# A change to a kernel

A Trainium2 kernel in Tile. Each change is traced through the code before it is run; then its result is given, and at the end why.

## The inputs

From the reference program:

~~~python
D_MODEL = 1024
BATCH = 1
SEQ = 512
DEPTH = 4
N_MIXERS = 3
N_MLA_LAYERS = (DEPTH + 2) // 3
N_SWA_LAYERS = (DEPTH + 1) // 3
N_FOX_LAYERS = DEPTH // 3
BLOCK = 128
NEG_INF = -1e30
RMS_EPS = 1e-6
LN_EPS = 1e-5
DEEPNORM_ALPHA = (2 * DEPTH) ** 0.25
DEEPNORM_BETA = (8 * DEPTH) ** -0.25
MLA_HEADS = 16
MLA_NOPE_DIM = 64
MLA_ROPE_DIM = 32
MLA_V_DIM = 64
MLA_Q_RANK = 384
MLA_KV_RANK = 256
ROPE_THETA = 10000.0
MLA_WIDTH = MLA_HEADS * MLA_V_DIM
MLA_IN = MLA_Q_RANK + MLA_KV_RANK + MLA_ROPE_DIM + MLA_WIDTH
SWA_Q_HEADS = 16
SWA_KV_HEADS = 4
SWA_GROUP = SWA_Q_HEADS // SWA_KV_HEADS
SWA_HEAD_DIM = 64
WINDOW = 128
SWA_WIDTH = SWA_Q_HEADS * SWA_HEAD_DIM
SWA_KV_WIDTH = SWA_KV_HEADS * SWA_HEAD_DIM
SWA_IN = 2 * SWA_WIDTH + 2 * SWA_KV_WIDTH
FOX_HEADS = 16
FOX_HEAD_DIM = 64
FOX_WIDTH = FOX_HEADS * FOX_HEAD_DIM
FOX_IN = 4 * FOX_WIDTH + FOX_HEADS
kernel_name = "hybrid_mla_swa_fox_deepnorm"
_drawn_inputs = setup_inputs
def setup_inputs(seed: int = 0) -> dict:
    key = jax.random.key(seed)
    ks = jax.random.split(key, 16)
    def nrm(k, shape, scale):
        return jax.random.normal(k, shape, jnp.float32) * scale
    return {
        "x": nrm(ks[0], (BATCH, SEQ, D_MODEL), 1.0),
        "ln_g": 1.0 + nrm(ks[1], (DEPTH, D_MODEL), 0.02),
        "ln_b": nrm(ks[2], (DEPTH, D_MODEL), 0.02),
        "mla_w_in": nrm(ks[3], (N_MLA_LAYERS, D_MODEL, MLA_IN), D_MODEL ** -0.5),
        "mla_q_norm": 1.0 + nrm(ks[4], (N_MLA_LAYERS, MLA_Q_RANK), 0.02),
        "mla_w_q_up": nrm(ks[5], (N_MLA_LAYERS, MLA_Q_RANK, MLA_HEADS * (MLA_NOPE_DIM + MLA_ROPE_DIM)), MLA_Q_RANK ** -0.5),
        "mla_kv_norm": 1.0 + nrm(ks[6], (N_MLA_LAYERS, MLA_KV_RANK), 0.02),
        "mla_w_kv_up": nrm(ks[7], (N_MLA_LAYERS, MLA_KV_RANK, MLA_HEADS * (MLA_NOPE_DIM + MLA_V_DIM)), MLA_KV_RANK ** -0.5),
        "mla_w_out": nrm(ks[8], (N_MLA_LAYERS, MLA_WIDTH, D_MODEL), DEEPNORM_BETA * MLA_WIDTH ** -0.5),
        "swa_w_in": nrm(ks[9], (N_SWA_LAYERS, D_MODEL, SWA_IN), D_MODEL ** -0.5),
        "swa_sinks": nrm(ks[10], (N_SWA_LAYERS, SWA_Q_HEADS), 0.5),
        "swa_w_out": nrm(ks[11], (N_SWA_LAYERS, SWA_WIDTH, D_MODEL), DEEPNORM_BETA * SWA_WIDTH ** -0.5),
        "fox_w_in": nrm(ks[12], (N_FOX_LAYERS, D_MODEL, FOX_IN), D_MODEL ** -0.5),
        "fox_b_f": jax.random.uniform(ks[13], (N_FOX_LAYERS, FOX_HEADS), jnp.float32, 1.0, 4.0),
        "fox_w_out": nrm(ks[14], (N_FOX_LAYERS, FOX_WIDTH, D_MODEL), DEEPNORM_BETA * FOX_WIDTH ** -0.5),
    }
def setup_inputs(seed=0):
    import zlib
    import numpy as np
    out = dict(_drawn_inputs(seed))
    spreads = {}
    factors = {'mla_q_norm': 8.0, 'mla_kv_norm': 8.0, 'swa_sinks': 8.0, 'fox_b_f': 2.877}
    for name, (base, spread) in spreads.items():
        noise = np.random.default_rng([zlib.crc32(name.encode()), seed]).standard_normal(out[name].shape)
        drawn = base * np.exp(spread * noise) if base else spread * noise
        out[name] = jnp.asarray(drawn.astype(out[name].dtype))
    for name, factor in factors.items():
        out[name] = (out[name] * factor).astype(out[name].dtype)
    return out
~~~

## The kernel

This version passes the check below.

~~~python
import math
from contextlib import ExitStack
from itertools import chain, islice
import numpy as np
import concourse.bass as bass
import concourse.tile as tile
from concourse import mybir
from concourse._compat import with_exitstack
from concourse.masks import make_identity
F32 = mybir.dt.float32
F32R = mybir.dt.float32r
AF = mybir.ActivationFunctionType
ALU = mybir.AluOpType
PSUM = bass.MemoryType.PSUM
DRAM = bass.MemoryType.DRAM
D = 1024
S = 512
NT = S // 128
DEPTH = 4
H = 16
NP = H // 2
ALPHA = float((2 * DEPTH) ** 0.25)
LN_EPS = 1e-5
RMS_EPS = 1e-6
QR, KR = 384, 256
NEG = 1e30
DVE_LO = "OT"
SUB = 1024
T_ORDER = (((0, 0), (0, 1)), ((1, 0), (1, 1)), ((0, 2), (1, 2)), ((2, 0), (2, 1)), ((0, 3), (1, 3)), ((2, 2), (2, 3)))
FOX_FIRST = (("K", 0), ("Q", 0), ("G", 0), ("K", 1), ("Q", 1), ("G", 1))
FOX_REST = (("Q", 2), ("K", 2), ("V", 1), ("Q", 3), ("K", 3), ("G", 2), ("Q", 4), ("K", 4), ("V", 2), ("G", 3), ("Q", 5), ("K", 5),
            ("G", 4), ("Q", 6), ("K", 6), ("G", 5), ("V", 3), ("Q", 7), ("K", 7), ("G", 6), ("G", 7))
def layer_units(kind):
    u = []
    if kind == 0:
        for t in range(3):
            u += [("T", t, 0, SUB), ("T", t, 1, SUB)]
        def V(qd):
            return [("V", qd, 0, 512)]
        u += [("G", 0, 0, SUB), ("G", 1, 0, SUB), ("QK", 0, 0, SUB)] + V(0)
        for p in range(NP - 1):
            u.append(("QK", p + 1, 0, SUB))
            if p % 2:
                u += V((p + 1) // 2)
            if p + 2 < NP:
                u.append(("G", p + 2, 0, SUB))
    elif kind == 1:
        u += [("V", 0, 0, SUB), ("V", 0, 1, SUB), ("K", 0, 0, SUB), ("K", 1, 0, SUB), ("Q", 0, 0, SUB), ("G", 0, 0, SUB),
              ("Q", 1, 0, SUB)]
        for p in range(NP - 1):
            u.append(("G", p + 1, 0, SUB))
            if p + 2 < NP:
                u.append(("Q", p + 2, 0, SUB))
    else:
        u += [("V", 0, 0, SUB), ("V", 0, 1, SUB), ("F", 0, 0, SUB)]
        for n, a in FOX_FIRST + FOX_REST:
            u += [(n, a, 0, SUB), (n, a, 1, SUB)] if n == "V" else [(n, a, 0, SUB)]
    for t in range(2):
        u += [("O", t, s, SUB) for s in range(4)]
    return u
def all_units():
    out = []
    off = 0
    for layer in range(DEPTH):
        for (n, a, b, c) in layer_units(layer % 3):
            out.append(((layer, n, a, b), off, c))
            off += 128 * c
    return out, off
def pack_weights(inp):
    units, total = all_units()
    flat = np.zeros((total,), np.float32)
    def kblk(w, lo=0, hi=None):
        k = w.shape[0] // 128
        return w.reshape(k, 128, w.shape[1])[lo:hi].transpose(1, 0, 2).reshape(128, -1)
    for (layer, n, a, b), off, c in units:
        kind, j = layer % 3, layer // 3
        if kind == 0:
            w_in, w_out = inp["mla_w_in"][j], inp["mla_w_out"][j]
            if n == "T":
                ro = QR + KR
                kr = w_in[:, ro:ro + 32]
                ks = np.concatenate([kr[:, 16:], kr[:, :16]], 1)
                w = np.concatenate([w_in[:, :ro], kr, kr, ks, ks], 1)[:, a * 256:(a + 1) * 256]
                v = kblk(w, 4 * b, 4 * b + 4)
            elif n == "QK":
                wq = inp["mla_w_q_up"][j]
                wk = inp["mla_w_kv_up"][j].reshape(KR, H, 128)[:, 2 * a:2 * a + 2, :64].reshape(KR, 128)
                parts = []
                for h in (2 * a, 2 * a + 1):
                    wh = wq[:, h * 96:(h + 1) * 96]
                    nope, r1, r2 = wh[:, :64], wh[:, 64:80], wh[:, 80:96]
                    cols = [nope, r1, r2, r2, r1] if h % 2 == 0 else [r1, r2, r2, r1, nope]
                    parts.append(kblk(np.concatenate(cols, 1)))
                v = np.concatenate(parts + [kblk(wk)], 1)
            elif n == "V":
                wv = inp["mla_w_kv_up"][j].reshape(KR, H, 128)[:, 4 * a:4 * a + 4, 64:].reshape(KR, 256)
                v = kblk(wv)
            elif n == "G":
                g0 = QR + KR + 32
                v = kblk(w_in[:, g0 + a * 128:g0 + (a + 1) * 128])
        elif kind == 1:
            w_in, w_out = inp["swa_w_in"][j], inp["swa_w_out"][j]
            if n == "V":
                v = kblk(w_in[:, 1280:1536], 4 * b, 4 * b + 4)
            elif n in ("K", "Q", "G"):
                g0 = {"Q": 0, "K": 1024, "G": 1536}[n]
                v = kblk(w_in[:, g0 + a * 128:g0 + (a + 1) * 128])
        else:
            w_in, w_out = inp["fox_w_in"][j], inp["fox_w_out"][j]
            if n == "V":
                v = kblk(w_in[:, 2048 + a * 256:2048 + (a + 1) * 256], 4 * b, 4 * b + 4)
            elif n in ("K", "Q", "G", "F"):
                g0 = {"Q": 0, "K": 1024, "F": 3072, "G": 3088}[n]
                v = kblk(w_in[:, g0 + a * 128:g0 + (a + 1) * 128])
        if n == "O":
            v = kblk(w_out[:, a * 512:(a + 1) * 512], 2 * b, 2 * b + 2)
        flat[off:off + 128 * c] = v.reshape(-1)
    return flat
def shape_consts():
    mask = np.zeros((128, S), np.float32)
    r = np.arange(128)
    mask[:, S - 128:] = np.where(r[None, :] <= r[:, None], 0.0, NEG)
    inv = (np.float32(10000.0) ** (-np.arange(0, 32, 2, dtype=np.float32) / np.float32(32))).astype(np.float32)
    ang = np.arange(S, dtype=np.float32)[:, None] * inv[None, :]
    cos, sin = np.cos(ang).astype(np.float32), np.sin(ang).astype(np.float32)
    c0 = -(96.0 ** -0.5)
    rope = np.concatenate([cos.T, cos.T, -sin.T, sin.T], 0) * c0
    nope = np.full((64, S), c0)
    cs = np.stack([np.concatenate([nope, rope], 0), np.concatenate([rope, nope], 0)], 1).astype(np.float32)
    cc = np.concatenate([cos] * 4, 1)
    ss = np.concatenate([-sin, sin] * 2, 1)
    krt = np.stack([cc, ss], 1).reshape(NT, 128, 2, 64).transpose(1, 0, 2, 3).astype(np.float32)
    slopes = 2.0 ** (-8.0 * np.arange(1, H + 1, dtype=np.float32) / H)
    dist = (r[:, None] + 128 - np.arange(256)[None, :]).astype(np.float32)
    ok = (dist >= 0) & (dist < 128)
    ali = np.where(ok[None], slopes[:, None, None].astype(np.float32) * dist[None], NEG).astype(np.float32)
    return {
        "mask": mask,
        "cs": np.ascontiguousarray(cs),
        "krt": np.ascontiguousarray(krt),
        "alibi": np.ascontiguousarray(ali.transpose(1, 0, 2)),
    }
class Net:
    def __init__(self, ctx, tc, t):
        self.tc, self.nc, self.t = tc, tc.nc, t
        nc = self.nc
        pool = lambda name, bufs, **k: ctx.enter_context(tc.tile_pool(name=name, bufs=bufs, **k))
        self.const = pool("const", 1)
        self.p_xT = pool("xT", 1)
        self.p_vo = pool("vo", 5)
        self.p_wr = pool("wr", 3)
        self.p_wh = pool("wh", 8)
        self.p_qk = pool("qk", 2)
        self.p_kk = pool("kk", 4)
        self.p_pt = pool("pt", 3)
        self.p_p = pool("p", 2)
        self.p_g = pool("g", 4)
        self.p_o = pool("o", 2)
        self.p_hc = pool("hc", 1)
        self.p_cq = pool("cq", 1)
        self.p_s = pool("s", 6)
        self.p_st = pool("st", 2)
        self.ps_p = pool("ps_p", 3, space=PSUM)
        self.ps_s = pool("ps_s", 2, space=PSUM)
        self.ps_t = pool("ps_t", 2, space=PSUM)
        self.ps_o = pool("ps_o", 1, space=PSUM)
        self.dram = pool("dr", 1, space=DRAM)
        units, _ = all_units()
        self.units = units
        self.index = {u[0]: i for i, u in enumerate(units)}
        self.split_done = 0
        self.raw_done = 0
        self.raw, self.wh = {}, {}
        self.n = 0
        self.layer = 0
        self.tail_of = 0
        self.hold = len(units)
        self.pending = []
        self.x_dram = self.dram.tile([NT, 128, D], F32, tag="xd", name="xd")
        self.c_dram = self.dram.tile([H, S], F32, tag="cd", name="cd")
        self.ident = self.const.tile([128, 128], F32, tag="ident", name="ident")
        make_identity(nc, self.ident)
        self.half = self.const.tile([128, 8], F32, tag="half", name="half")
        nc.vector.memset(self.half[:], -0.5)
    def nm(self, s):
        self.n += 1
        return f"{s}_{self.n}"
    def load_consts(self):
        nc, t = self.nc, self.t
        self.mask = self.const.tile([128, S], F32, tag="mask", name="mask")
        nc.sync.dma_start(self.mask[:], t["mask"])
        self.cs = self.const.tile([128, 2, S], F32, tag="cs", name="cs")
        nc.sync.dma_start(self.cs[:], t["cs"])
        self.gain = self.const.tile([128, 2, 5], F32, tag="gain", name="gain")
        nc.sync.dma_start(self.gain[:], t["gain"])
        self.sink = self.const.tile([128, H], F32, tag="sink", name="sink")
        nc.sync.dma_start(self.sink[:], t["sinks"][0:1, :].to_broadcast([128, H]))
        self.nsink = self.const.tile([128, H], F32, tag="nsink", name="nsink")
        nc.vector.tensor_scalar(self.nsink[:], self.sink[:], -1.0, None, op0=ALU.mult)
        self.bf = self.const.tile([H, 1], F32, tag="bf", name="bf")
        nc.sync.dma_start(self.bf[:], t["bf"])
    def _raw(self, i):
        while self.raw_done <= i and self.raw_done < len(self.units):
            k = self.raw_done
            _, off, c = self.units[k]
            r = self.p_wr.tile([128, SUB], F32, tag="wr", name=self.nm("wr"))
            self.nc.sync.dma_start(r[:, :c], self.t["w"][off:off + 128 * c].rearrange("(p n) -> p n", p=128))
            self.raw[k] = r
            self.raw_done += 1
    def _wtile(self, k):
        layer, name, a, b = self.units[k][0]
        if (name == "T" or (name == "V" and layer % 3)) and a == 0:
            pool, tag = ((self.p_qk, "qk"), (self.p_pt, "PT"))[b]
        elif name == "O" and a == 1 and b < 2:
            if b == 0:
                self.cq_w = self.p_cq.tile([128, 4, SUB], F32R, tag="cq", name=self.nm("wo"))
            return [self.cq_w[:, 2 * b + i, :] for i in range(2)]
        else:
            pool, tag = self.p_wh, "wh"
        return [pool.tile([128, SUB], F32R, tag=tag, name=self.nm("w")) for _ in range(2)]
    def _split(self, i):
        nc = self.nc
        while self.split_done <= i and self.split_done < len(self.units):
            k = self.split_done
            u = self.units[k][0]
            if u[0] > self.layer or (u[1] == "O" and u[2] == 1 and u[0] >= self.tail_of):
                return
            c = self.units[k][2]
            self._raw(k)
            w = self._wtile(k)
            r = self.raw.pop(k)
            nc.scalar.copy(w[0][:, :c], r[:, :c])
            eng = nc.vector if self.units[k][0][1] in DVE_LO else nc.gpsimd
            for a in range(0, c, 512):
                b = min(a + 512, c)
                eng.tensor_tensor(w[1][:, a:b], r[:, a:b], w[0][:, a:b].bitcast(F32), op=ALU.subtract)
            self.wh[k] = w
            self.split_done += 1
            self._raw(k + 2)
    def W(self, *key):
        i = self.index[key]
        self._split(max(i, min(i + 3, self.hold)))
        return self.wh[i]
    def mm(self, out, l, r, start, stop):
        self.nc.tensor.matmul(out, l, r, start=start, stop=stop)
    def lo(self, out, src, hi, eng=None):
        (eng or self.nc.vector).tensor_tensor(out, src, hi.bitcast(F32), op=ALU.subtract)
    def bank(self):
        return self.ps_p.tile([128, 512], F32, tag="pp", name=self.nm("pp"))
    def tproj_steps(self, w, off, nk, xh, xl, done, per=4):
        seq = [(0, 0, k) for k in range(nk)] + [(0, 1, k) for k in range(nk)] + [(1, 0, k) for k in range(nk)]
        w = w()
        ps = self.bank()
        for i, (wi, xi, k) in enumerate(seq):
            self.mm(ps[:], w[wi][:, off + k * 128:off + (k + 1) * 128], (xl if xi else xh)(k), i == 0, i == len(seq) - 1)
            if i % per == per - 1 and i + 1 < len(seq):
                yield
        done(ps)
        yield
    def xproj(self, key, done):
        return self.tproj_steps(lambda: self.W(*key), 0, 8, self.xh, self.xl, done)
    def run(self, *gens):
        for g in gens:
            for _ in g:
                pass
    def tokproj_steps(self, out, ws, n, lhs, tb, ks, start, stop, per=8):
        seq = [(k, a, b) for k in ks for (a, b) in ((0, 0), (1, 0), (0, 1))]
        for i, (k, a, b) in enumerate(seq):
            w, off = ws(k)
            self.mm(out, lhs(k, a, tb), w[b][:, off:off + n], start and i == 0, stop and i == len(seq) - 1)
            if i % per == per - 1:
                yield
    def x_transposes(self, xt, tb):
        nc = self.nc
        for g in range(2):
            ps = self.ps_t.tile([128, 512], F32, tag="pt", name=self.nm("pxt"))
            for k in range(4):
                c = (4 * g + k) * 128
                v = ps[:, k * 128:(k + 1) * 128]
                nc.tensor.transpose(v, xt[:, c:c + 128], self.ident[:])
            src = ps[:].rearrange("p (k n) -> p k n", n=128)
            hi = self.xT[:, 0, 4 * g:4 * g + 4, tb * 128:(tb + 1) * 128]
            lo = self.xT[:, 1, 4 * g:4 * g + 4, tb * 128:(tb + 1) * 128]
            nc.scalar.copy(hi, src)
            self.lo(lo, src, hi)
    def xh(self, k):
        return self.xT[:, 0, k, :]
    def xl(self, k):
        return self.xT[:, 1, k, :]
    def xblk(self, k, a, tb):
        return self.xT[:, a, k, tb * 128:(tb + 1) * 128]
    def gate_fin(self, ps):
        nc = self.nc
        g = self.p_g.tile([128, S], F32, tag="g", name=self.nm("g"))
        nc.scalar.activation(g[:], ps[:], AF.Tanh, scale=0.5)
        nc.vector.scalar_tensor_tensor(g[:], in0=g[:], scalar=1.0, in1=ps[:], op0=ALU.add, op1=ALU.mult)
        return g
    def gate(self, key, store, p):
        def done(ps):
            store[p] = self.gate_fin(ps)
        return self.xproj(key, done)
    def v_fin(self, v2, ps, tb):
        nc = self.nc
        src = ps.rearrange("p (h d) -> p h d", d=64)
        nc.scalar.activation(v2[:, tb, :, 0:64], src, AF.Copy, scale=0.5)
        nc.vector.scalar_tensor_tensor(v2[:, tb, :, 64:128], in0=src, scalar=0.5, in1=v2[:, tb, :, 0:64].bitcast(F32),
                                       op0=ALU.mult, op1=ALU.subtract)
    def vproj(self, keys, nk, lhs, store, qd, tbs=range(NT)):
        per = 4 if len(keys) == 2 else nk
        ps = None
        for tb in tbs:
            if tb == NT - 1:
                self.flush()
            ws = [self.W(*k) for k in keys]
            if qd not in store:
                store[qd] = self.p_vo.tile([128, NT, 4, 128], F32R, tag="vo", name=self.nm("v"))
            if tb % 2 == 0:
                ps = self.bank()
            out = ps[:, tb % 2 * 256:tb % 2 * 256 + 256]
            yield from self.tokproj_steps(out, lambda k: (ws[k // per], (k % per) * 256), 256, lhs, tb, range(nk), True, True,
                                            8 if nk == 8 else 6)
            self.v_fin(store[qd], out, tb)
        yield
    def softmax_tail(self, Ps, m, sums, h, sink=None):
        nc = self.nc
        if sink is not None:
            nc.vector.tensor_scalar(m[:], m[:], self.nsink[:, h:h + 1], None, op0=ALU.min)
        for v, c in Ps:
            nc.scalar.activation(v, v, AF.Exp, bias=m[:, c:c + 1], scale=-1.0, accum_out=sums[:, c:c + 1])
        if sink is not None:
            es = self.p_s.tile([128, NT], F32, tag="es", name=self.nm("es"))
            nc.scalar.activation(es[:], m[:], AF.Exp, bias=self.sink[:, h:h + 1], scale=1.0)
            nc.vector.tensor_tensor(sums[:], sums[:], es[:], op=ALU.add)
        rs = self.p_s.tile([128, NT], F32, tag="rs", name=self.nm("rs"))
        nc.vector.reciprocal(rs[:], sums[:])
        for v, c in Ps:
            if c == NT - 1:
                nc.scalar.activation(v, v, AF.Copy, scale=rs[:, c:c + 1])
            else:
                nc.gpsimd.tensor_tensor(v, v, rs[:, c:c + 1].to_broadcast([128, v.shape[1]]), op=ALU.mult)
    def ptile(self, qb):
        return self.p_p.tile([128, 128 * (qb + 1)], F32, tag=f"P{qb}", name=self.nm("P"))
    def attn_s(self, h, st):
        env = {}
        def step(qb):
            if qb == 0:
                env["passes"] = st["passes"](h)
                env["bias"] = st["bias"](h)
                env["m"] = self.p_s.tile([128, NT], F32, tag="m", name=self.nm("m"))
                env["P"] = []
            n = 128 * (qb + 1)
            ps = self.ps_s.tile([128, 512], F32, tag="ss", name=self.nm("ss"))
            for i, (q, k) in enumerate(env["passes"]):
                self.mm(ps[:, :n], q[:, qb * 128:(qb + 1) * 128], k[:, :n], i == 0, i == len(env["passes"]) - 1)
            P = self.ptile(qb)
            env["bias"](qb, ps, P, env["m"])
            env["P"].append((P[:, :n], qb))
            if qb == NT - 1:
                sums = self.p_s.tile([128, NT], F32, tag="sm", name=self.nm("sm"))
                self.softmax_tail(env["P"], env["m"], sums, h)
                st["P"][h] = env["P"]
        return [lambda qb=qb: step(qb) for qb in range(NT)]
    CAUSAL_BANKS = ((0,), (1,), (2, 3))
    def pt_evac(self, ps, n):
        nc = self.nc
        pt = self.p_pt.tile([128, 2, 512], F32R, tag="PT", name=self.nm("PT"))
        nc.scalar.copy(pt[:, 0, :n], ps[:, :n])
        self.lo(pt[:, 1, :n], ps[:, :n], pt[:, 0, :n])
        return pt
    def attn_t(self, h, st):
        nc = self.nc
        def step(kbs):
            Ps = [v for v, _ in st["P"][h]]
            ps = self.ps_t.tile([128, 512], F32, tag="pt", name=self.nm("ptt"))
            c, locs = 0, []
            for kb in kbs:
                locs.append((kb, c))
                for qb in range(kb, NT):
                    nc.tensor.transpose(ps[:, c:c + 128], Ps[qb][:, kb * 128:(kb + 1) * 128], self.ident[:])
                    c += 128
            pt = self.pt_evac(ps, c)
            for kb, c0 in locs:
                st["PT"].setdefault(h, []).append((pt, c0, kb * 128, (NT - kb) * 128, kb))
        return [lambda k=k: step(k) for k in self.CAUSAL_BANKS]
    def attn_pv(self, h, st):
        nc = self.nc
        v2 = st["v2"](h)
        o_ps = self.ps_o.tile([128, 512], F32, tag="oo", name=self.nm("oo"))
        items = st["PT"].pop(h)
        nmm = 2 * len(items)
        i = 0
        for pt, c0, q0, n, kb in items:
            for a in range(2):
                self.mm(o_ps[:, q0:q0 + n], v2(kb), pt[:, a, c0:c0 + n], st["start"](kb) and a == 0, i == nmm - 1)
                i += 1
        p, odd = divmod(h, 2)
        if not odd:
            st["o"] = self.p_o.tile([128, S], F32, tag="o", name=self.nm("o"))
        o = st["o"]
        hc = self.p_hc.tile([128, S], F32, tag="hc", name=self.nm("hc"))
        a, b = (slice(64, 128), slice(0, 64)) if odd else (slice(0, 64), slice(64, 128))
        nc.scalar.copy(hc[a, :], o_ps[b, :])
        nc.vector.tensor_tensor(o[a, :], o_ps[a, :], hc[a, :], op=ALU.add)
        if odd:
            g = st["gate"].pop(p)
            if p % 2 == 0:
                st["oT"].append(self.p_vo.tile([128, 2, 2, S], F32R, tag="vo", name=self.nm("oT")))
            oT = st["oT"][-1]
            nc.gpsimd.tensor_tensor(o[:], o[:], g[:], op=ALU.mult)
            nc.scalar.copy(oT[:, p % 2, 0, :], o[:])
            self.lo(oT[:, p % 2, 1, :], o[:], oT[:, p % 2, 0, :], nc.gpsimd)
    def out_begin(self, layer, st):
        st["acc"] = {}
        st["stat"] = self.p_st.tile([128, NT, 2, 6], F32, tag="stat", name=self.nm("stat"))
        def steps():
            self.load_residual(layer, st)
            for tb in range(3):
                yield from self.out_mm(layer, st, 0, tb, list(range(6)), False)
            for tb in range(3):
                yield from self.out_mm(layer, st, 0, tb, [6], False)
            yield from self.out_mm(layer, st, 0, 3, list(range(7)), False)
            yield from self.out_mm(layer, st, 1, 0, list(range(6)), False)
        st["of"] = steps()
    def out_part(self, layer, st, n):
        if "of" not in st:
            self.out_begin(layer, st)
        yield from islice(st["of"], n)
    def out_mm(self, layer, st, half, tb, ks, stop):
        if (half, tb) not in st["acc"]:
            if (half, tb) in ((0, 3), (1, 0)):
                st["acc"][(half, tb)] = self.ps_s.tile([128, 512], F32, tag="ss", name=self.nm("po"))
            else:
                st["acc"][(half, tb)] = self.bank()
        out = st["acc"][(half, tb)][:]
        oT = st["oT"]
        return self.tokproj_steps(out, lambda k: (self.W(layer, "O", half, k // 2), (k % 2) * 512), 512,
                                  lambda k, a, b: oT[k // 2][:, k % 2, a, b * 128:(b + 1) * 128], tb, ks, ks[0] == 0, stop, 3)
    def out_res(self, layer, st, half, tb, out):
        nc = self.nc
        r = st["r"][tb][:, half * 512:(half + 1) * 512]
        nc.vector.scalar_tensor_tensor(r, in0=r, scalar=ALPHA, in1=out, op0=ALU.mult, op1=ALU.add)
        nc.vector.bn_stats(st["stat"][:, tb, half, :], r)
    def load_residual(self, layer, st):
        nc = self.nc
        st["r"] = []
        for tb in range(NT):
            r = self.p_kk.tile([128, D], F32, tag="kk", name=self.nm("r"))
            src = self.t["x"][tb * 128:(tb + 1) * 128, :] if layer == 0 else self.x_dram[tb]
            nc.sync.dma_start(r[:], src)
            st["r"].append(r)
    def load_gb(self, layer, st):
        nc = self.nc
        gb = []
        for n in ("ln_g", "ln_b"):
            for c in range(0, D, 512):
                r = self.ptile(3) if n == "ln_g" else self.p_o.tile([128, 512], F32, tag="o", name=self.nm(n))
                nc.sync.dma_start(r[:], self.t[n][layer:layer + 1, c:c + 512].to_broadcast([128, 512]))
                gb.append(r)
        st["gb"] = gb
    def layernorm(self, layer, st, tb):
        nc = self.nc
        r = st["r"][tb]
        mv = self.p_s.tile([128, 2], F32, tag="mv", name=self.nm("mv"))
        rstd = self.p_s.tile([128, 1], F32, tag="ve", name=self.nm("ve"))
        with self.tc.high_priority():
            nc.vector.bn_aggr(mv[:], st["stat"][:, tb].rearrange("p a b -> p (a b)"))
            nc.vector.tensor_scalar(rstd[:], mv[:, 1:2], LN_EPS, None, op0=ALU.add)
            nc.gpsimd.tensor_tensor(rstd[:], rstd[:], self.half[:, 0:1], op=ALU.pow)
        halves = [r[:, c * 512:(c + 1) * 512] for c in range(2)]
        for c, v in enumerate(halves):
            nc.vector.scalar_tensor_tensor(v, in0=v, scalar=mv[:, 0:1], in1=st["gb"][c][:], op0=ALU.subtract, op1=ALU.mult)
        for c, v in enumerate(halves):
            nc.vector.scalar_tensor_tensor(v, in0=v, scalar=rstd[:], in1=st["gb"][2 + c][:], op0=ALU.mult, op1=ALU.add)
        dst = self.t["out"][tb * 128:(tb + 1) * 128, :] if layer == DEPTH - 1 else self.x_dram[tb]
        nc.sync.dma_start(dst, r[:])
    def run_heads(self, layer, st, fills, pre=iter(()), npre=3):
        st["P"], st["PT"], st["oT"] = {}, {}, []
        for f in st["s_fn"](0, st):
            f()
            self.run(islice(pre, npre))
        self.run(pre)
        for h in range(H - 2):
            sn, tn = st["s_fn"](h + 1, st), st["t_fn"](h, st)
            slots = [sn[:2], sn[2:3], sn[3:]] + [[t] for t in tn] + [[], [lambda: self.attn_pv(h, st)]]
            gens, total = fills[h]
            n, done = len(slots), 0
            gen = chain.from_iterable(gens)
            for i, sl in enumerate(slots):
                for f in sl:
                    f()
                want = (total * (i + 1) + n - 1) // n
                while done < want:
                    next(gen, None)
                    done += 1
            self.run(gen)
        with self.tc.manual_schedule(engines={mybir.EngineType.PE}):
            self.tail(layer, st)
    def tail(self, layer, st):
        h = H - 2
        self.tail_of = layer + 1
        sn, tn, tl = st["s_fn"](h + 1, st), st["t_fn"](h, st), st["t_fn"](h + 1, st)
        f = lambda n: [lambda: self.run(self.out_part(layer, st, n))]
        seq = sn[:2] + tn[:1] + sn[2:3] + tn[1:2] + sn[3:] + tn[2:] + f(4) + [lambda: self.attn_pv(h, st)] + f(6)
        seq += tl[:1] + f(1) + tl[1:] + f(3) + [lambda: self.attn_pv(h + 1, st)] + f(99)
        for s in seq:
            s()
        self.finish(layer, st)
    def finish(self, layer, st):
        nc = self.nc
        last = layer == DEPTH - 1
        self.load_gb(layer, st)
        self.layer = layer + 1
        for tb in range(NT):
            self.run(self.out_mm(layer, st, 0, tb, [7], True))
            self.out_res(layer, st, 0, tb, st["acc"][(0, tb)][:])
        if not last:
            self.new_xT()
        for tb in range(NT):
            self.run(self.out_mm(layer, st, 1, tb, list(range(8)) if tb else [6, 7], True))
            self.out_res(layer, st, 1, tb, st["acc"][(1, tb)][:])
            self.layernorm(layer, st, tb)
            if tb and not last:
                self.x_transposes(st["r"][tb - 1], tb - 1)
        if not last:
            self.pending.append(lambda: self.x_transposes(st["r"][NT - 1], NT - 1))
    def flush(self):
        while self.pending:
            self.pending.pop(0)()
    def new_xT(self):
        self.xT = self.p_xT.tile([128, 2, 8, S], F32R, tag="xT", name=self.nm("xT"))
    def mla(self, layer):
        nc = self.nc
        j = layer // 3
        st = {"gate": {}, "outs": None}
        krt = self.p_g.tile([128, NT, 2, 64], F32, tag="g", name=self.nm("krt"))
        nc.sync.dma_start(krt[:], self.t["krt"])
        cqk = [self.p_kk.tile([128, 1024], F32, tag="kk", name=self.nm("cqk")) for _ in range(NT)]
        ssq = self.p_s.tile([128, 4, NT], F32, tag="ssq", name=self.nm("ssq"))
        pieces = {0: [(0, 256, 0)], 1: [(0, 128, 1), (128, 128, 2)], 2: [(0, 128, 3)]}
        rr = self.p_s.tile([128, NT, 2], F32, tag="rr", name=self.nm("rr"))
        def t_block(t, tb, out):
            ws = [self.W(layer, "T", t, 0), self.W(layer, "T", t, 1)]
            self.run(self.tokproj_steps(out, lambda k: (ws[k // 4], (k % 4) * 256), 256, self.xblk, tb, range(8), True, True))
            nc.vector.tensor_copy(cqk[tb][:, t * 256:(t + 1) * 256], out)
            for o, n, c in pieces[t]:
                jk = self.ptile(1 + tb % 2)
                nc.scalar.activation(jk[:, :n], out[:, o:o + n], AF.Square, accum_out=ssq[:, c, tb:tb + 1])
        def t_norm(tb):
            x = cqk[tb]
            for a, n in ((0, QR), (1, KR)):
                v = rr[:, tb, a:a + 1]
                nc.vector.tensor_tensor(v, ssq[:, 2 * a, tb:tb + 1], ssq[:, 2 * a + 1, tb:tb + 1], op=ALU.add)
                nc.vector.tensor_scalar(v, v, 1.0 / n, RMS_EPS, op0=ALU.mult, op1=ALU.add)
            with self.tc.high_priority():
                nc.gpsimd.tensor_tensor(rr[:, tb, :], rr[:, tb, :], self.half[:, :2], op=ALU.pow)
            nc.vector.tensor_scalar(x[:, QR:QR + KR], x[:, QR:QR + KR], rr[:, tb, 1:2], None, op0=ALU.mult)
            nc.vector.tensor_scalar(x[:, :QR], x[:, :QR], rr[:, tb, 0:1], None, op0=ALU.mult)
            a, b = x[:, 640:704], x[:, 704:768]
            nc.vector.tensor_tensor(a, a, krt[:, tb, 0, :], op=ALU.mult)
            nc.vector.tensor_tensor(b, b, krt[:, tb, 1, :], op=ALU.mult)
            nc.vector.tensor_tensor(a, a, b, op=ALU.add)
        self.hold = self.index[(layer, "T", 2, 1)]
        for pair in T_ORDER:
            ps = self.bank()
            if pair[0] == (2, 2):
                self.hold = len(self.units)
            if pair[0] == (0, NT - 1):
                self.flush()
            for i, (t, tb) in enumerate(pair):
                t_block(t, tb, ps[:, i * 256:(i + 1) * 256])
            for t, tb in pair:
                if t == 2:
                    t_norm(tb)
        for p in range(2):
            self.run(self.gate((layer, "G", p, 0), st["gate"], p))
        cT = self.p_cq.tile([128, 2, 5, S], F32R, tag="cq", name=self.nm("cT"))
        for c in (3, 4, 0, 1, 2):
            ps = self.ps_t.tile([128, 512], F32, tag="pt", name=self.nm("pc"))
            for tb in range(NT):
                nc.tensor.transpose(ps[:, tb * 128:(tb + 1) * 128], cqk[tb][:, c * 128:(c + 1) * 128], self.ident[:])
            g = self.gain[:, j, c:c + 1]
            nc.scalar.activation(cT[:, 0, c, :], ps[:], AF.Copy, scale=g)
            nc.vector.scalar_tensor_tensor(cT[:, 1, c, :], in0=ps[:], scalar=g, in1=cT[:, 0, c, :].bitcast(F32),
                                           op0=ALU.mult, op1=ALU.subtract)
        ps = self.ps_t.tile([128, 512], F32, tag="pt", name=self.nm("pkr"))
        for tb in range(NT):
            nc.tensor.transpose(ps[:64, tb * 128:(tb + 1) * 128], cqk[tb][:, 640:704], self.ident[:])
        kt = [[self.p_kk.tile([128, 2, S], F32R, tag="kk", name=self.nm("kt")) for _ in range(2)] for _ in range(2)]
        for odd in range(2):
            rows = slice(0, 64) if odd else slice(64, 128)
            t = kt[odd][0]
            nc.scalar.copy(t[rows, 0, :], ps[:64, :])
            self.lo(t[rows, 1, :], ps[:64, :], t[rows, 0, :])
            nc.sync.dma_start(kt[odd][1][rows].bitcast(F32), t[rows].bitcast(F32))
        cqh, cql = (lambda k: cT[:, 0, k, :]), (lambda k: cT[:, 1, k, :])
        ckh, ckl = (lambda k: cT[:, 0, 3 + k, :]), (lambda k: cT[:, 1, 3 + k, :])
        qt = {}
        def kproj(p):
            def done(ps):
                for odd in range(2):
                    rows = slice(64, 128) if odd else slice(0, 64)
                    t = kt[odd][p % 2]
                    nc.scalar.copy(t[rows, 0, :], ps[rows, :])
                    self.lo(t[rows, 1, :], ps[rows, :], t[rows, 0, :])
            return self.tproj_steps(lambda: self.W(layer, "QK", p, 0), 768, 2, ckh, ckl, done, 3)
        def qproj(h):
            p, odd = divmod(h, 2)
            def done(ps):
                nc.vector.tensor_tensor(ps[:], ps[:], self.cs[:, odd, :], op=ALU.mult)
                t = self.p_qk.tile([128, 2, S], F32R, tag="qk", name=self.nm("q"))
                nc.scalar.copy(t[:, 0, :], ps[:])
                self.lo(t[:, 1, :], ps[:], t[:, 0, :])
                qt[h] = t
            return self.tproj_steps(lambda: self.W(layer, "QK", p, 0), 384 * odd, 3, cqh, cql, done, 3)
        def passes(h):
            p, odd = divmod(h, 2)
            q, k = qt.pop(h), kt[odd][p % 2]
            return [(q[:, 0, :], k[:, 0, :]), (q[:, 0, :], k[:, 1, :]), (q[:, 1, :], k[:, 0, :])]
        def bias(h):
            def f(qb, ps, P, m):
                n = 128 * (qb + 1)
                nc.vector.tensor_tensor_reduce(out=P[:, :n], in0=ps[:, :n], in1=self.mask[:, S - n:], scale=1.0, scalar=3e38,
                                               op0=ALU.add, op1=ALU.min, accum_out=m[:, qb:qb + 1])
            return f
        vs = {}
        vlhs = lambda k, a, tb: cT[:, a, 3 + k, tb * 128:(tb + 1) * 128]
        vp = lambda qd, tbs=range(NT): self.vproj([(layer, "V", qd, 0)], 2, vlhs, vs, qd, tbs)
        gp = lambda p: self.gate((layer, "G", p, 0), st["gate"], p)
        st.update(passes=passes, bias=bias, start=lambda kb: kb == 0, s_fn=self.attn_s, t_fn=self.attn_t,
                  v2=lambda h: (lambda kb: vs[h // 4][:, kb, h % 4, :]))
        self.run(kproj(0), qproj(0))
        fills = []
        op = lambda n: self.out_part(layer, st, n)
        for p in range(NP - 1):
            g = gp(p + 2) if p + 2 < NP else iter(())
            fills.append(([kproj(p + 1), qproj(2 * p + 2), islice(g, 3)], 8))
            fills.append(([qproj(2 * p + 3)] + ([vp((p + 1) // 2)] if p % 2 else []) + [g], 11 if p % 2 else 6))
        fills[12] = (fills[12][0] + [op(4)], 9)
        fills[13] = (fills[13][0] + [op(6)], 9)
        self.run_heads(layer, st, fills, chain(qproj(1), vp(0)), 5)
    def swa(self, layer):
        nc = self.nc
        st = {"gate": {}, "outs": None}
        ali = self.p_cq.tile([128, H, 256], F32, tag="cq", name=self.nm("ali"))
        nc.sync.dma_start(ali[:], self.t["alibi"])
        vs = {}
        self.run(self.vproj([(layer, "V", 0, 0), (layer, "V", 0, 1)], 8, self.xblk, vs, 0))
        kt = {}
        self.run(self.kproj((layer, "K", 0, 0), kt, 0), self.kproj((layer, "K", 1, 0), kt, 1))
        qt = {}
        qp = lambda p: self.qproj((layer, "Q", p, 0), qt, p)
        gp = lambda p: self.gate((layer, "G", p, 0), st["gate"], p)
        def s_fn(h, st):
            env = {}
            kv = h // 4
            def step(qb):
                if qb == 0:
                    env["m"] = self.p_s.tile([128, NT], F32, tag="m", name=self.nm("m"))
                    env["passes"] = self.stacked_passes(qt, *kt[kv // 2], h, kv % 2)
                    if h % 2 == 1:
                        qt.pop(h // 2)
                    env["P"] = []
                if qb % 2 == 0:
                    env["ps"] = self.ps_s.tile([128, 2, 256], F32, tag="ss", name=self.nm("ss"))
                ps, m, pss = env["ps"], env["m"], env["passes"]
                P = self.ptile(qb)
                k0, n = (0, 128) if qb == 0 else ((qb - 1) * 128, 256)
                for a, (q, k) in enumerate(pss):
                    self.mm(ps[:, qb % 2, 256 - n:], q[:, qb * 128:(qb + 1) * 128], k[:, k0:k0 + n], a == 0, a == len(pss) - 1)
                nc.vector.tensor_tensor_reduce(out=P[:, :n], in0=ps[:, qb % 2, 256 - n:], in1=ali[:, h, 256 - n:],
                                               scale=1.0, scalar=3e38, op0=ALU.add, op1=ALU.min,
                                               accum_out=m[:, qb:qb + 1])
                env["P"].append((P[:, :n], qb))
                if qb == NT - 1:
                    sums = self.p_s.tile([128, NT], F32, tag="sm", name=self.nm("sm"))
                    self.softmax_tail(env["P"], m, sums, h, sink=True)
                    st["P"][h] = env["P"]
            return [lambda qb=qb: step(qb) for qb in range(NT)]
        def t_fn(h, st):
            def step(kbs):
                Ps = [v for v, _ in st["P"][h]]
                blk = lambda qb, own: Ps[qb][:, -128:] if own else Ps[qb][:, :128]
                ps = self.ps_t.tile([128, 512], F32, tag="pt", name=self.nm("ptt"))
                c, locs = 0, []
                for kb in kbs:
                    locs.append((kb, c))
                    for qb in (kb, kb + 1):
                        if qb < NT:
                            nc.tensor.transpose(ps[:, c:c + 128], blk(qb, qb == kb), self.ident[:])
                            c += 128
                pt = self.pt_evac(ps, c)
                for kb, c0 in locs:
                    st["PT"].setdefault(h, []).append((pt, c0, kb * 128, min(256, (NT - kb) * 128), kb))
                if len(st["PT"][h]) == NT:
                    a = st["PT"][h]
                    st["PT"][h] = [a[0], a[2], a[1], a[3]]
            return [lambda k=k: step(k) for k in ((0, 1), (2, 3))]
        st.update(start=lambda kb: kb == 0, s_fn=s_fn, t_fn=t_fn, v2=lambda h: (lambda kb: vs[0][:, kb, h // 4, :]))
        self.run(qp(0), gp(0), qp(1))
        fills = []
        for p in range(NP - 1):
            fills.append(([gp(p + 1)], 6))
            fills.append(([qp(p + 2)] if p + 2 < NP else [self.out_part(layer, st, 6)], 6))
        self.run_heads(layer, st, fills)
    def k_fin(self, ps):
        nc = self.nc
        kl = self.p_kk.tile([128, 2, S], F32R, tag="kk", name=self.nm("kl"))
        kd = self.p_kk.tile([128, 2, S], F32R, tag="kk", name=self.nm("kd"))
        nc.scalar.copy(kl[:, 0, :], ps[:])
        self.lo(kl[:, 1, :], ps[:], kl[:, 0, :])
        for odd in range(2):
            rows = slice(64 * odd, 64 * odd + 64)
            for half in range(2):
                nc.sync.dma_start(kd[64 * half:64 * half + 64, odd, :].bitcast(F32), kl[rows, 0, :].bitcast(F32))
        return kd, kl
    def kproj(self, key, store, p):
        def done(ps):
            store[p] = self.k_fin(ps)
        return self.xproj(key, done)
    def qproj(self, key, store, p):
        nc = self.nc
        def done(ps):
            t = self.p_qk.tile([128, 2, S], F32R, tag="qk", name=self.nm("q"))
            for odd in range(2):
                own = slice(64 * odd, 64 * odd + 64)
                oth = slice(64 - 64 * odd, 128 - 64 * odd)
                nc.scalar.activation(t[own, odd, :], ps[own, :], AF.Copy, scale=-0.125)
                nc.vector.scalar_tensor_tensor(t[oth, odd, :], in0=ps[own, :], scalar=-0.125, in1=t[own, odd, :].bitcast(F32),
                                               op0=ALU.mult, op1=ALU.subtract)
            store[p] = t
        return self.xproj(key, done)
    def stacked_passes(self, qt, kd, kl, h, kside):
        odd = h % 2
        q = qt[h // 2][:, odd, :]
        rows = slice(64 * odd, 64 * odd + 64)
        if odd == kside:
            return [(q, kd[:, kside, :]), (q[rows], kl[rows, 1, :])]
        return [(q, kd[:, kside, :]), (q[rows], kl[rows, 1, :])]
    def fox(self, layer):
        nc = self.nc
        st = {"gate": {}, "outs": None}
        vs, qt, kt = {}, {}, {}
        vp = lambda qd, tbs=range(NT): self.vproj([(layer, "V", qd, 0), (layer, "V", qd, 1)], 8, self.xblk, vs, qd, tbs)
        env = {}
        self.run(vp(0), self.xproj((layer, "F", 0, 0), lambda ps: env.update(ps=ps)))
        ps = env["ps"]
        z = self.p_g.tile([H, S], F32, tag="g", name=self.nm("z"))
        e = self.p_g.tile([H, S], F32, tag="g", name=self.nm("e"))
        nc.vector.tensor_scalar(z[:], ps[:H, :], self.bf[:, 0:1], None, op0=ALU.add)
        nc.scalar.activation(e[:], z[:], AF.Abs)
        nc.scalar.activation(e[:], e[:], AF.Exp, scale=-1.0)
        nc.scalar.activation(e[:], e[:], AF.Ln, bias=1.0)
        nc.vector.tensor_scalar(z[:], z[:], 0.0, None, op0=ALU.min)
        nc.vector.tensor_tensor(z[:], z[:], e[:], op=ALU.subtract)
        cum = self.p_g.tile([H, S], F32, tag="g", name=self.nm("cum"))
        nc.vector.memset(e[:], 1.0)
        nc.vector.tensor_tensor_scan(cum[:], e[:], z[:], 0.0, op0=ALU.mult, op1=ALU.add)
        nc.sync.dma_start(self.c_dram[:], cum[:])
        cb = self.p_cq.tile([128, 2, 2, S], F32, tag="cq", name=self.nm("cb"))
        def load_c(h):
            b = h % 2
            nc.sync.dma_start(cb[:, b, 0, :], self.c_dram[h:h + 1, :].to_broadcast([128, S]))
            v = lambda i: cb[:, b, i, :].rearrange("p (a n) -> p a n", n=128)
            nc.gpsimd.tensor_tensor(v(1), v(0), self.mask[:, S - 128:].unsqueeze(1).to_broadcast([128, NT, 128]), op=ALU.add)
        def bias(h):
            load_c(h)
            b = h % 2
            def f(qb, ps, P, m):
                n = 128 * qb
                if qb:
                    nc.vector.tensor_tensor_reduce(out=P[:, :n], in0=ps[:, :n], in1=cb[:, b, 0, :n], scale=1.0, scalar=3e38,
                                                   op0=ALU.add, op1=ALU.min, accum_out=m[:, qb:qb + 1])
                nc.vector.tensor_tensor_reduce(out=P[:, n:n + 128], in0=ps[:, n:n + 128], in1=cb[:, b, 1, n:n + 128], scale=1.0,
                                               scalar=(m[:, qb:qb + 1] if qb else 3e38), op0=ALU.add, op1=ALU.min,
                                               accum_out=m[:, qb:qb + 1])
            return f
        def passes(h):
            p, odd = divmod(h, 2)
            r = self.stacked_passes(qt, kt[p][0], kt[p][1], h, odd)
            if odd:
                qt.pop(p), kt.pop(p)
            return r
        qp = lambda p: self.qproj((layer, "Q", p, 0), qt, p)
        kp = lambda p: self.kproj((layer, "K", p, 0), kt, p)
        gp = lambda p: self.gate((layer, "G", p, 0), st["gate"], p)
        st.update(passes=passes, bias=bias, start=lambda kb: kb == 0, s_fn=self.attn_s, t_fn=self.attn_t,
                  v2=lambda h: (lambda kb: vs[h // 4][:, kb, h % 4, :]))
        make = {"Q": qp, "K": kp, "G": gp, "V": vp}
        self.run(*(make[n](a) for n, a in FOX_FIRST))
        rest = chain.from_iterable(make[n](a) for n, a in FOX_REST)
        fills = [([islice(rest, 12)], 12) for _ in range(H - 4)]
        fills += [([rest, self.out_part(layer, st, n)], 4 + n) for n in (4, 6)]
        self.run_heads(layer, st, fills)
@with_exitstack
def trunk(ctx, tc, t):
    net = Net(ctx, tc, t)
    nc = net.nc
    x0 = []
    for tb in range(NT):
        r = net.p_kk.tile([128, D], F32, tag="kk", name=net.nm("x0"))
        nc.sync.dma_start(r[:], t["x"][tb * 128:(tb + 1) * 128, :])
        x0.append(r)
    net._raw(1)
    net.load_consts()
    net.new_xT()
    for tb in range(NT):
        net.x_transposes(x0[tb], tb)
    for layer in range(DEPTH):
        (net.mla, net.swa, net.fox)[layer % 3](layer)
def kernel(**inputs):
    import concourse.bacc as bacc
    from concourse.bass_utils import run_bass_kernel_spmd
    inp = {k: np.asarray(v) for k, v in inputs.items()}
    nm = inp["mla_q_norm"].shape[0]
    gain = np.concatenate([inp["mla_q_norm"], inp["mla_kv_norm"]], 1).reshape(nm, 5, 128).transpose(2, 0, 1)
    arrays = {
        "x": inp["x"].reshape(S, D),
        "ln_g": inp["ln_g"],
        "ln_b": inp["ln_b"],
        "gain": gain,
        "sinks": inp["swa_sinks"],
        "bf": inp["fox_b_f"].reshape(H, 1),
        "w": pack_weights(inp),
    }
    arrays.update(shape_consts())
    arrays = {k: np.ascontiguousarray(v) for k, v in arrays.items()}
    nc = bacc.Bacc("TRN2", target_bir_lowering=False, num_devices=1)
    t, feed = {}, {}
    for k, v in arrays.items():
        t[k] = nc.dram_tensor(f"in_{k}", v.shape, mybir.dt.from_np(v.dtype), kind="ExternalInput").ap()
        feed[f"in_{k}"] = v
    t["out"] = nc.dram_tensor("out", (S, D), F32, kind="ExternalOutput").ap()
    with tile.TileContext(nc, schedule_with_timeline_sim=True) as tc:
        trunk(tc, t)
    r = run_bass_kernel_spmd(nc, [feed], core_ids=[0])
    return r.results[0]["out"].reshape(1, S, D)
~~~

## The check

Each version is built for the chip and then run in the instruction-level simulator with its race detector on. The run must end, and the outputs must be finite and agree with the reference within bounds. A version can fail by a data race, a semaphore race, a deadlock, NaN or inf, wrong values, a read of memory that it has not written, or a refusal by the build. The simulator fills memory that was never written with NaN and refuses most reads of bytes that still belong to an earlier tile. Tile gives a tile its slot at its first write; tiles of one tag take their slots in the order in which the code first writes them, while other ready work may be reordered; a deadlock over slots is found when the kernel is built. The race detector takes semaphore waits and drains, with what follows from them, as order. Queue order serves between TensorE's matmuls and transposes, except in the row-tile case below; on another engine it does not order a compute instruction's write after an earlier compute instruction's read, whatever the distance. It also counts as data races, when nothing orders them, two engines on one PSUM bank and 32-partition quadrant, reads included; two matmuls from different row tiles of one tiling mode into one bank and quadrant; and two Pool instructions in which different Q7 cores both read or both write the same 16 partitions, the cores being counted from each operand's start partition. A wait on an engine's compute instruction covers its earlier compute instructions. Most reads of SBUF or PSUM bytes last written under another tensor's name are refused, padding included.

## Change 1, to the kernel above

~~~diff
--- before.py
+++ after.py
@@ -155,7 +155,7 @@
         self.p_pt = pool("pt", 3)
         self.p_p = pool("p", 2)
         self.p_g = pool("g", 4)
-        self.p_o = pool("o", 2)
+        self.p_o = pool("o", 1)
         self.p_hc = pool("hc", 1)
         self.p_cq = pool("cq", 1)
         self.p_s = pool("s", 6)
~~~

### Trace

1. The diff has one hunk: `self.p_o = pool("o", 2)` becomes `pool("o", 1)`. It alters the slot count of the SBUF pool `p_o`, tag "o", from two to one. No shape, index, PSUM bank or instruction changes. SBUF use drops by one slot of 128 × 512 fp32, 2048 bytes per partition.

2. Tiles drawn from `p_o` appear in two places, both with `tag="o"` and shape [128, 512] fp32.
- `attn_pv`: `st["o"] = self.p_o.tile([128, S], F32, tag="o", ...)`, for even heads only.
- `load_gb`: `r = self.ptile(3) if n == "ln_g" else self.p_o.tile([128, 512], F32, tag="o", ...)`, inside `for c in range(0, D, 512)`.

3. Lifetimes in `attn_pv`. Head h=0 (p=0, odd=0) creates tile o0 and writes rows 0:64 with `nc.vector.tensor_tensor(o[a, :], o_ps[a, :], hc[a, :], op=ALU.add)`. Head 1 writes rows 64:128, then runs the gate multiply on GpSimd, `nc.scalar.copy(oT[:, p % 2, 0, :], o[:])`, and `self.lo(oT[:, p % 2, 1, :], o[:], ...)`. That `lo` is the last access of o0. Head 2 creates o1. Do the last readers of o0 need anything that comes after o1's first write? They need `g = st["gate"].pop(p)`, the "vo" slot for `oT` and `o_ps` of head 1, all traced in or before `attn_pv(1)`. None depends on o1, so o1 waits for o0's release and then proceeds.

4. Middle and last trips. For p=3 (heads 6, 7) the pattern repeats: o3 is first written in `attn_pv(6)`, after `attn_pv(5)` traced the last reads of o2. For p=7 (heads 14, 15) the calls come from `tail`, inside the manual TensorE schedule. o7's first write waits on o6's readers from `attn_pv(13)`, traced before `tail`. `o_ps` of head 14 is held in the single `ps_o` slot until then, and o6's readers do not need it. In trace order only one attention tile of tag "o" is live at a time, which one slot serves.

5. `load_gb`, run by hand for layer 0. For n="ln_g": c=0 and c=512 take two tiles of tag "P3" from `p_p`, which has 2 slots; these are gb[0] and gb[1]. For n="ln_b": c=0 gives gb[2] and c=512 gives gb[3], both tag "o". Each is first written by `nc.sync.dma_start(r[:], ...)`. gb[2] takes the single slot once o7 is released after `attn_pv(15)`. gb[3] can take the slot only after every accessor of gb[2] has finished.

6. Who reads gb[2]? In `layernorm`, `nc.vector.scalar_tensor_tensor(v, in0=v, scalar=rstd[:], in1=st["gb"][2 + c][:], ...)` for c=0, 1. `finish` calls `self.layernorm(layer, st, tb)` for tb=0..3, so gb[2] is read four times, the last in tb=3, c=0, and gb[3] is read four times, the first in tb=0, c=1. In trace order the two tiles overlap.

7. Can reordering of ready work undo the overlap? It would need all four c=0 reads of gb[2] to run before gb[3] is loaded, and so before any c=1 final operation. The tb=3, c=0 read needs `rstd` for tb=3, from `bn_aggr` over `stat[:, 3]`, from `out_res(layer, st, 1, 3, ...)`, from the matmuls of `out_mm(layer, st, 1, 3, ...)`. Data alone does not tie these to gb[3]: the slots for `mv` and `rstd` come from `p_s` with 6 slots, and the accumulators (1,1), (1,2), (1,3) come from `bank()` and are released by `out_res`.

8. TensorE order decides it. `tail` and `finish` run under `self.tc.manual_schedule(engines={mybir.EngineType.PE})`, whose definition is not printed; by its name it pins TensorE to trace order. Independently of that, tile order ties the same work. Trip tb=1 traces `self.x_transposes(st["r"][0], 0)`, whose transposes read all of r[0], including columns 512:1024 that need gb[3]. These transposes precede the matmuls of (1,2) and (1,3) in TensorE's trace. The Trainium skill, page "PSUM — Partial Sum Buffer", states that matmuls start and complete in program order, and its page "TensorE: Matmul & The Clock Gate" says a transpose is a matmul. With that order kept, the cycle is: gb[3] load waits for gb[2]'s release; that waits for layernorm tb=3, c=0; that waits for the (1,3) matmuls; they queue behind the g=1 transposes of r[0]; those wait for layernorm tb=0, c=1; that waits for the gb[3] load.

9. Correction to step 8: no tile order independent of the manual schedule was found. The transposes write tag "pt" tiles and the matmuls tag "pp" tiles, so only the pinned TensorE order closes the cycle. In layer 3, `last` is true, no transposes are traced, and reordering could serve one slot. Layers 0 to 2 hold the cycle.

10. Weighing. No race arises, since slot reuse is ordered by releases, and space shrinks. The attention use fits one slot. The bias pair gb[2], gb[3] needs two slots in `finish` of layer 0, where the TensorE order forbids finishing gb[2]'s reads first. The forecast is a deadlock over the "o" slot, found at build; a pass would need TensorE to hoist the (1,2) and (1,3) matmuls past those transposes.

Verdict before the run: it deadlocks (chance of passing: 5 in 100).

### Result

The version deadlocked.

~~~text
DeadlockException: Deadlock detected!
Tile ali_580_3044 (needed by I-3045, InstDMACopy from kernel.py::645) is waiting for a slot of tag 'cq' of pool 'cq' (bufs=1); all of that tag's slots are held by wo_526_2672.
Tile ln_b_552_2828 (needed by I-2829, InstDMACopy from kernel.py::457) is waiting for a slot of tag 'o' of pool 'o' (bufs=1); all of that tag's slots are held by ln_b_551_2826.
Tile w_584_3053 (needed by I-3055, InstTensorCopy from kernel.py::232) is waiting for a slot of tag 'wh' of pool 'wh' (bufs=8); all of that tag's slots are held by w_533_2721, w_534_2722, w_546_2797, w_547_2798, w_560_2865, w_561_2866, w_581_3046, w_582_3047.
Tile wr_594_3186 (needed by I-3187, InstDMACopy from kernel.py::207) is waiting for a slot of tag 'wr' of pool 'wr' (bufs=3); all of that tag's slots are held by wr_562_2870, wr_583_3051, wr_586_3058.
If the tiles on a line above must be live at the same time, raise bufs= for their tag or give some of them another tag.
  line 833, in kernel: with tile.TileContext(nc, schedule_with_timeline_sim=True) as tc:
~~~

## Trying a fix

Steps 6 and 8 found this fault: `ln_b_552_2828` is gb[3], kept out of the one "o" slot by gb[2], `ln_b_551_2826`. The repair can hold both halves at once; tag "hc" has the right size and is idle after the layer's last `attn_pv`.

~~~diff
--- before.py
+++ after.py
@@ -454,5 +454,6 @@
         for n in ("ln_g", "ln_b"):
             for c in range(0, D, 512):
-                r = self.ptile(3) if n == "ln_g" else self.p_o.tile([128, 512], F32, tag="o", name=self.nm(n))
+                pool, tag = (self.p_hc, "hc") if c else (self.p_o, "o")
+                r = self.ptile(3) if n == "ln_g" else pool.tile([128, 512], F32, tag=tag, name=self.nm(n))
                 nc.sync.dma_start(r[:], self.t[n][layer:layer + 1, c:c + 512].to_broadcast([128, 512]))
                 gb.append(r)
~~~

Both bias halves can now be live through `finish`: gb[2] in "o", gb[3] in "hc", each waiting only for head 15's uses. The next layer's first `hc` and `o` tiles wait for layernorm reads traced earlier. SBUF does not grow, since both tiles are [128, 512] fp32. The remaining risk is the single "o" slot in attention of later layers, which the first message could have hidden; in trace order those tiles never overlap. Chance of passing: 93 in 100.

The patched version passed the check.

The run confirms that one "o" slot serves attention in all four layers once gb[3] lies in "hc"; it does not show which link closed the cycle, and the patched version was not run on a chip. The patch cures the fault for the check and keeps the saved slot. It ties the gb[3] load and the next layer's first `hc` tile to one slot. Putting gb[2] in "hc" instead would separate the halves equally.

## Why change 1 failed

The rule is that Tile frees a slot only after the last access of the tile in it, so two tiles of one tag that must be live together need two slots. It comes from slot release, and the message's closing advice says the same. With `self.p_o = pool("o", 2)` both `ln_b` halves stayed resident through the four `layernorm` trips, which protected the `load_gb` lines. The TensorE link of step 8 is likely; the message does not name it.

On a chip. The build stops while the instructions are being ordered, so no program exists and nothing reaches a chip.

The trace in hindsight. Steps 5, 6 and 8 decided it. Step 8's "Independently of that, tile order ties the same work" is false: the accumulators (1,2) and (1,3) are tag "pp" and the transposes tag "pt", so tag order links neither; step 9 withdrew it. Step 8 also rested on the unprinted definition of `manual_schedule`, guessed from its name. The first result settles step 10's doubt: reordering did not free the slot. The patched version bears out steps 3 and 4, that one slot serves the attention tiles. Step 9's remark that layer 3 could be served by one slot was not run, since the patched version parts the two halves in every layer.

To carry over. When a pool's `bufs` is lowered, list every `tile()` call on that tag, including helpers that borrow it such as `load_gb`, and count the tiles that are live together in trace order, from first write to last access. If there are more than slots, check whether a data dependence, a wait for another slot or a pinned engine order prevents an earlier tile's last access from running before the next tile's first write.
